# A change to a kernel

A Trainium2 kernel in raw Bass. Each change is traced through the code before it is run; then its result is given, and at the end why.

## The inputs

From the reference program:

~~~python
D_MODEL = 1024
BATCH = 1
SEQ = 256
DEPTH = 2
GRID_W = 64
CTX_LEN = 256
RET_HEADS = 4
RET_DK = 128
RET_DV = 256
RET_CHUNK = 128
RET_GAMMA_EXP0 = 5
NA_HEADS = 8
NA_DH = 64
NA_KH_MAX = 8
NA_KW = 16
FOU_GROUPS = 4
FOU_DG = 128
N_BRANCH = 3
D_FF = 2816
ROPE_BASE = 10000.0
LN_EPS = 1e-6
RET_QK_W = RET_HEADS * RET_DK
RET_V_W = RET_HEADS * RET_DV
NA_W = NA_HEADS * NA_DH
FOU_W = FOU_GROUPS * FOU_DG
SPLIT_SIZES = (RET_QK_W, RET_QK_W, RET_V_W, RET_V_W, NA_W, NA_W, NA_W, FOU_W, N_BRANCH * D_MODEL)
SPLIT_POINTS = tuple(sum(SPLIT_SIZES[:i + 1]) for i in range(len(SPLIT_SIZES) - 1))
D_IN = sum(SPLIT_SIZES)
DEEPNORM_ALPHA = (2 * DEPTH) ** 0.25
DEEPNORM_BETA = (8 * DEPTH) ** -0.25
kernel_name = 'hybrid_retention_natten_fnet_prefix_trunk'
~~~

The reference program's inputs, by name, type and shape:

~~~text
x: float32 [1, 256, 1024]
c: float32 [1, 1024]
ctx: float32 [1, 256, 1024]
c_ctx: float32 [1024]
ada_w: float32 [2, 1024, 9216]
ada_b: float32 [2, 9216]
ln_w: float32 [2, 3, 1024]
ln_b: float32 [2, 3, 1024]
ffa_w1: float32 [2, 1024, 2816]
ffa_w3: float32 [2, 1024, 2816]
ffa_w2: float32 [2, 2816, 1024]
mix_w_in: float32 [2, 1024, 8192]
ret_decay_logit: float32 [2, 2, 4]
ret_gn_w: float32 [2, 1024]
ret_gn_b: float32 [2, 1024]
ret_w_out: float32 [2, 1024, 1024]
na_rpb: float32 [2, 8, 15, 31]
na_w_out: float32 [2, 512, 1024]
fou_w_out: float32 [2, 512, 1024]
mix_w_o: float32 [2, 1024, 1024]
ffb_w1: float32 [2, 1024, 2816]
ffb_w3: float32 [2, 1024, 2816]
ffb_w2: float32 [2, 2816, 1024]
~~~

## The kernel

This version passes the check below. Parts that the changes do not touch are left out, as marked.

~~~python
import itertools
from contextlib import ExitStack
import concourse.bass as bass
from concourse import mybir
F32 = mybir.dt.float32
F32R = mybir.dt.float32r
ALU = mybir.AluOpType
ACT = mybir.ActivationFunctionType
AXX = mybir.AxisListType.X
P = 128
D = 1024
KD = D // P
SEQ = CTX = 256
TOK = SEQ + CTX
NT = TOK // P
LT = SEQ // P
DEPTH = 2
FF = 2816
KF = FF // P
GRID_W = 64
ROWS = SEQ // GRID_W
RH, DK, DV = 4, 128, 256
NH, DH = 8, 64
FG = 4
RPB_R, RPB_C = 15, 31
TAB = 128
EPS = 1e-6
ALPHA = float((2 * DEPTH) ** 0.25)
C_RQ, C_RK, C_RV, C_RG = 0, 512, 1024, 2048
C_NQ, C_NK, C_NV, C_FU, C_GT = 3072, 3584, 4096, 4608, 5120
RING = 4
TAIL = RING
UN = 1024
FFN_IT = KF // 2
SUBS = 3 * DEPTH
AR = 2
FFN_ADA = (2, 1, 1, 2, 1, 1, 0) * 3 + (0,)
N_FIRST = 2 * KD
N_FFN = FFN_IT * 4
def plan():
    at, u = {}, 0
    def put(name, n):
        nonlocal u
        at[name] = u
        u += n
    put("first", N_FIRST)
    for l in range(DEPTH):
        put(("w13", 3 * l), N_FFN)
        put(("w2", 3 * l), KF)
        put(("ret_in", l), 4 * 4)
        put(("rv", l), 8)
        put(("fu", l), 4)
        put(("na_in", l), 2 * 4)
        put(("nv", l), 4)
        put(("merge", l), 8 * 5)
        put(("wo", l), 8)
        put(("w13", 3 * l + 2), N_FFN)
        put(("w2", 3 * l + 2), KF)
    at["end"] = u
    return at
def trunk(nc, io, out):
    AT = plan()
    END = AT["end"]
    ctx = ExitStack()
    with ctx:
        def sem(name):
            return ctx.enter_context(nc.semaphore(name))
        def sb(name, shape, dt=F32, scope=ctx):
            return scope.enter_context(nc.sbuf_tensor(name, shape, dt))
        ps = ctx.enter_context(nc.psum_tensor("ps", [P, 8, 512], F32))
        x = sb("x_res", [P, NT, D])
        raw = sb("raw", [P, RING, UN])
# ... lines 73 to 93 left out
        c2 = sb("c2", [P, 2, KD])
# ... lines 95 to 101 left out
        def transition(scope):
            return (sb("lnw" + scope.tag, [P, D], scope=scope), sb("lnb" + scope.tag, [P, D], scope=scope),
                    sb("tA" + scope.tag, [P, 2, D], scope=scope), sb("tB" + scope.tag, [P, NT, D], scope=scope))
# ... lines 105 to 150 left out
        tab = nc.dram_tensor("rpb_table", [DEPTH, NH, RPB_R, TAB], F32).ap()
        loaded = [sem(f"loaded{i}") for i in range(RING)]
        w_rounded, w_split, unit_done = sem("w_rounded"), sem("w_split"), sem("unit_done")
        c_in, ident_in, const_in, pad_zero, pad_in, tab_in, dist_in, dft_in, adab_in = [
            sem(n) for n in ("c_in", "ident_in", "const_in", "pad_zero", "pad_in", "tab_in", "dist_in", "dft_in", "adab_in")]
        x_in, tables_set, c_sig, c_silu = [sem(n) for n in ("x_in", "tables_set", "c_sig", "c_silu")]
        lg_abs, lg_exp, lg_ready = sem("lg_abs"), sem("lg_exp"), sem("lg_ready")
        ada_loaded = [sem(f"ada_loaded{i}") for i in range(AR)]
        ada_step, adab_turned, adab_copied, adab_ready = [sem(n) for n in ("ada_step", "adab_turned", "adab_copied", "adab_ready")]
        gbias_in, first_mm, ada_mm, gate_ready, mods_ready = [sem(n) for n in ("gbias_in", "first_mm", "ada_mm", "gate_ready", "mods_ready")]
# ... lines 161 to 180 left out
        def tiles(i):
            return NT if i < SUBS - 2 else LT
        def htiles(i):
            return NT if i < SUBS - 1 else LT
        def post0(i):
            return sum(tiles(j) for j in range(i))
        def pre0(i):
            return sum(htiles(j) for j in range(i))
        def y0(i):
            return sum(tiles(j) - 1 for j in range(i))
        def width(i):
            return tiles(i) * P
        def mid(l):
            return TOK if l < DEPTH - 1 else SEQ
        ffns = [i for i in range(SUBS) if i % 3 != 1]
        def ff0(i):
            return KF * ffns.index(i)
        def stage0(i):
            return sum(KF if j % 3 != 1 else KD for j in range(i))
        IN_A = 28
        r_items = [[(h, s) for h in range(RH) for s in range(2 if l < DEPTH - 1 else 1)] for l in range(DEPTH)]
        n_items = [[(h, s, q) for h in range(NH) for s in range(2 if l < DEPTH - 1 else 1) for q in range(LT)]
                   for l in range(DEPTH)]
        f_items = [[(gr, s) for gr in range(FG) for s in range(2 if l < DEPTH - 1 else 1)] for l in range(DEPTH)]
        r0 = [0, len(r_items[0])]
        n0 = [0, len(n_items[0])]
        f0 = [0, len(f_items[0])]
        N_CONST = 10
        SCORE_BANKS = (0, 1, 6)
        def streams(i):
            return 2 if tiles(i) == NT else 1
        def early(l):
            return 2 // (len(r_items[l]) // RH)
        def key_n(item):
            return TOK if item[1] == 0 else CTX
        def chunks(i):
            return [(i, 2)] + ([(i + 1, 0), (i + 1, 1)] if i + 1 < SUBS else [])
        def ada0(i):
            return KD * sum(len(chunks(j)) for j in range(i))
        def gate_halves(i):
            return 2 * sum(streams(j) for j in range(i))
        def chunk_streams(s, w):
            return streams(s) if w == 2 else htiles(s) // LT
        def ada_sums(i):
            return gate_halves(i) + 2 * i
        MERGE_ADA = KD + 2
        ada_ops = list(itertools.accumulate((chunk_streams(s, w) for i in range(SUBS) for s, w in chunks(i) for _ in range(KD)),
                                            initial=0))
        def load_bias(queue, l, h):
            for r in range(ROWS):
                row = (l * NH + h) * RPB_R + 7 - r
                src = bass.AP(tab.tensor, offset=row * TAB, ap=[[1, GRID_W], [TAB, ROWS], [1, GRID_W]])
                part = (r % 2) * GRID_W
                queue.dma_start(bias[part:part + GRID_W, h % 2, r // 2, :].rearrange("p (r c) -> p r c", r=ROWS), src)\
                     .then_inc(bias_in[h % 2], 16)
        block = ctx.enter_context(nc.Block())
        @block.sync
        def _(sp):
            def unit(u, src):
                if u >= N_FIRST + RING:
                    sp.wait_ge(w_split, u - RING + 1)
                elif u >= RING:
                    sp.wait_ge(unit_done, u - RING + 1)
                s = u % RING
                k = src.shape[1]
                sp.dma_start(raw[:, s, :].rearrange("p (k n) -> p k n", k=k), src).then_inc(loaded[s], 16)
            def ada_load(i, n):
                s, w = chunks(i)[n // KD]
                kt, m = n % KD, ada0(i) + n
                if m >= AR:
                    sp.wait_ge(ada_step, ada_ops[m - AR + 1])
                sp.dma_start(araw[:, m % AR, :], io["ada_w"][s // 3, kt * P:(kt + 1) * P, bass.ds((s % 3 * 3 + w) * D, D)])\
                  .then_inc(ada_loaded[m % AR], 16)
            def gate_bias(i):
                if i:
                    sp.wait_ge(gate_ready, gate_halves(i))
                c = (i % 3 * 3 + 2) * D
                sp.dma_start(gbias[:], io["ada_b"][i // 3, c:c + D].partition_broadcast(P)).then_inc(gbias_in, 16)
            def rows(w, c0, n, k0=0, k1=KD):
                return w[k0 * P:k1 * P, bass.ds(c0, n)].rearrange("(k p) n -> p k n", p=P)
            sp.dma_start(c2[:, 0, :], io["c"].rearrange("a (k p) -> p (a k)", p=P), allow_slow_non_contiguous=True).then_inc(c_in, 16)
            sp.dma_start(c2[:, 1, :], io["c_ctx"].rearrange("(k p) -> p k", p=P), allow_slow_non_contiguous=True).then_inc(c_in, 16)
            for u in range(N_FIRST):
                unit(u, rows(io["ada_w"][0], u * P, P))
            def ln_params(i, T):
                lnw, lnb = T[0], T[1]
                if i % 3 == 1:
                    sp.wait_ge(unit_done, AT["wo", i // 3])
                elif i >= 1:
                    sp.wait_ge(ff_mul, 2 + ff0(i) + 1)
                sp.dma_start(lnw[:], io["ln_w"][i // 3, i % 3].partition_broadcast(P)).then_inc(ln_in, 16)
                sp.dma_start(lnb[:], io["ln_b"][i // 3, i % 3].partition_broadcast(P)).then_inc(ln_in, 16)
            def ffn(i):
                l, w = i // 3, "ffa" if i % 3 == 0 else "ffb"
                w1, w3, w2 = io[w + "_w1"][l], io[w + "_w3"][l], io[w + "_w2"][l]
                u = AT["w13", i]
                gate_bias(i)
                n_ada = KD * len(chunks(i))
                issued = 0
                for p in range(KF):
                    unit(u + 2 * p, rows(w1, p * P, P))
                    upto = min(n_ada, sum(FFN_ADA[:max(p - 4, 0)]) + AR)
                    for n in range(issued, upto):
                        ada_load(i, n)
                    issued = upto
                    unit(u + 2 * p + 1, rows(w3, p * P, P))
# ... lines 287 to 339 left out
            for t in range(LT):
                sp.wait_ge(x_ready, post0(SUBS - 1) + t + 1)
                sp.dma_start(out[0, t * P:(t + 1) * P, :], x[:, t, :]).then_inc(stored, 16)
            sp.wait_ge(stored, 16 * LT)
        @block.scalar
        def _(act):
            A = nc.scalar
            def rounded(u):
                if u >= END:
                    return
                s = u % RING
                act.wait_ge(loaded[s], 16 * (u // RING + 1))
                act.wait_ge(unit_done, u - RING + 1)
                A.activation(wh[:, s, :], raw[:, s, :], ACT.Copy).then_inc(w_rounded, 1)
            def norm(i, tB, u):
                def pre_scale(t):
                    act.wait_ge(pre_rstd, pre0(i) + t + 1)
                    A.activation(tB[:, t], x[:, t], ACT.Identity, scale=mv[:, 1, t, 2:3],
                                 bias=mv[:, 1, t, 3:4]).then_inc(pre_norm, 1)
                def modulate(t):
                    act.wait_ge(h_turned, pre0(i) + t + 1)
                    y = ps[:, 2 * t:2 * t + 2].rearrange("p a n -> p (a n)").rearrange("p (k n) -> p k n", k=KD)
                    s = t // LT
                    for k in range(KD):
                        ins = A.activation(tB[:, t, k * P:(k + 1) * P], y[:, k], ACT.Identity, scale=modT[:, i % 2, 1, k, s:s + 1],
                                           bias=modT[:, i % 2, 0, k, s:s + 1])
                    ins.then_inc(h_mod, 1)
                def round_h(t):
                    if t < NT - 1:
                        act.wait_ge(h_mod, (NT - 1) * i + t + 1)
                    else:
                        act.wait_ge(h_mod_last, i + 1)
                    A.activation(hh[:, :, t * P:(t + 1) * P], tB[:, t].rearrange("p (k n) -> p k n", k=KD),
                                 ACT.Copy).then_inc(h_hi, 1)
                n = htiles(i)
                if i == 0:
                    for t in range(n):
                        pre_scale(t)
                    for j in range(RING):
                        rounded(N_FIRST + j)
                else:
                    for t in range(LT):
                        pre_scale(t)
                        for j in range(2):
                            rounded(u + 2 * t + j)
                act.wait_ge(mods_ready, 2 * (i + 1))
                for t in range(LT):
                    modulate(t)
                    round_h(t)
                if i > 0:
                    for t in range(LT, n):
                        pre_scale(t)
                for t in range(LT, n):
                    if t < NT - 1:
                        modulate(t)
                    round_h(t)
            def form_b(i, u, src, n, ready, base, per):
                N = width(i)
                sh_ = (stage_m if i % 3 == 1 else stage_f)[0]
                for k0 in range(n):
                    if k0 >= TAIL:
                        rounded(u + RING + k0 - TAIL)
                    act.wait_ge(ready, base + per * (k0 + 1))
                    if k0 >= TAIL:
                        act.wait_ge(unit_done, u + k0 - TAIL + 1)
                    A.activation(sh_[:, k0 % TAIL, 0:N], src[:, k0, 0:N], ACT.Copy).then_inc(stage_hi, 1)
            def ffn(i):
                N = htiles(i) * P
                u, m = AT["w13", i], ff0(i)
                for p in range(KF):
                    v, j = u + 2 * p, p % 2
                    rounded(v + 4)
                    act.wait_ge(unit_done, v + 1)
                    act.wait_ge(ff_mul, m + p + 1)
                    A.activation(T_ffn[2][:, j, 0:N], ps[:, 2 * j, 0:N], ACT.Sigmoid).then_inc(ff_sig, 1)
                    rounded(v + 5)
                form_b(i, AT["w2", i], g, KF, ff_mul, 2 + m, 1)
            def decay(l, h):
                f, b = 2 * l * RH + h, (2 * l + 1) * RH + h
                act.wait_ge(dec_arg, RH * l + h + 1)
                if RH * l + h >= 1:
                    act.wait_ge(dec_ready, RH * l + h)
                A.activation(dec[:, h % 2, 0:2], dec[:, h % 2, 0:2], ACT.Exp)
                A.activation(dec2[:], dist[:, 2], ACT.Exp, scale=small[:, 5, f:f + 1])
                A.activation(dec[:, h % 2, 2:4], dist[:, 3], ACT.Exp, scale=small[:, 5, b:b + 1]).then_inc(dec_exp, 1)
            def retention(l):
                items, b = r_items[l], r0[l]
                per = len(items) // RH
                for h in range(1, early(l)):
                    decay(l, h)
                for t in range(len(items)):
                    act.wait_ge(r_out, b + t + 1)
                    if t >= 1:
                        act.wait_ge(r_var, b + t)
                    A.activation(rq2[:], ps[:, 4 + t % 3].rearrange("p (a n) -> p a n", a=2), ACT.Square).then_inc(r_sq, 1)
                    if t + 2 < len(items) and (t + 2) % per == 0 and (t + 2) // per >= early(l):
                        decay(l, (t + 2) // per)
# ... lines 437 to 460 left out
            def mixer(l):
                i, N = 3 * l + 1, mid(l)
                u = AT["ret_in", l]
                for j in range(16):
                    rounded(u + 4 + j)
                act.dma_start(dist[:], io["k_dist"]).then_inc(dist_in, 16)
                act.dma_start(dft_d[:], io["k_dft_d"]).then_inc(dft_in, 16)
                act.dma_start(dft_n[:], io["k_dft_n"]).then_inc(dft_in, 16)
                for p in range(4):
                    act.wait_ge(in_copied, 4 + IN_A * l + 2 * p + 2)
# ... lines 471 to 493 left out
                for t in range(NT):
                    act.wait_ge(*((nv_tile, (NT - 1) * l + t + 1) if t < NT - 1 else (unit_done, u + 4)))
                    A.copy(nv[:, t], ps[:, t]).then_inc(nv_copied, 1)
                attention(l, N)
# ... lines 498 to 500 left out
                def gate(v, mm, w):
                    act.wait_ge(unit_done, v + 2 * w + 1)
                    act.wait_ge(g_sum, 40 * l + 5 * mm + 2 * w + 1)
                    A.activation(sg[:, w, 0:N], ps[:, (0, 2, 5)[w], 0:N], ACT.Sigmoid).then_inc(g_sig, 1)
# ... lines 505 to 517 left out
            for t in range(LT):
                act.dma_start(x[:, t, :], io["x"][0, t * P:(t + 1) * P, :]).then_inc(x_in, 16)
                act.dma_start(x[:, LT + t, :], io["ctx"][0, t * P:(t + 1) * P, :]).then_inc(x_in, 16)
            act.wait_ge(c_in, 32)
            A.activation(c2s[:], c2[:], ACT.Sigmoid).then_inc(c_sig, 1)
            act.dma_start(ident[:], io["k_ident"]).then_inc(ident_in, 16)
            for l in range(DEPTH):
                act.dma_start(adarow[:, l, :], io["ada_b"][l].rearrange("(r c) -> r c", c=P)).then_inc(adab_in, 16)
            act.wait_ge(pad_zero, 1)
            for l in range(DEPTH):
                act.dma_start(pad[:, l, 48:48 + RPB_C], io["na_rpb"][l].rearrange("h r c -> (h r) c")).then_inc(pad_in, 16)
            norm(0, T_ffn[3], N_FIRST)
            for dst, name in ((flip, "k_flip"), (swap, "k_swap"), (ropeC, "k_rope_c"), (ropeS, "k_rope_s"), (wmask, "k_wmask")):
                act.dma_start(dst[:], io[name]).then_inc(const_in, 16)
            for l in range(DEPTH):
                act.dma_start(gnw[:, l, :], io["ret_gn_w"][l].rearrange("(k p) -> p k", p=P), allow_slow_non_contiguous=True).then_inc(const_in, 16)
                act.dma_start(gnb[:, l, :], io["ret_gn_b"][l].rearrange("(k p) -> p k", p=P), allow_slow_non_contiguous=True).then_inc(const_in, 16)
            act.dma_start(lgt[:], io["ret_decay_logit"].rearrange("l d h -> (l d h)").partition_broadcast(P)).then_inc(const_in, 16)
            act.wait_ge(pad_in, 16 * DEPTH)
            for l in range(DEPTH):
# ... lines 538 to 552 left out
        def _(pool):
            G = nc.gpsimd
            steps = [0]
            def link(ins):
                steps[0] += 1
                ins.then_inc(pool_step, 1)
                pool.wait_ge(pool_step, steps[0])
            def rstd(which, t, done):
                m = mv[:, which, t]
                link(G.tensor_scalar(m[:, 1:2], m[:, 1:2], EPS, None, ALU.add))
                ins = G.tensor_tensor(m[:, 2:3], m[:, 1:2], nhalf[:, 0:1], ALU.pow)
                if which == 0:
                    ins.then_inc(done, 1)
                    return
                link(ins)
                link(G.tensor_tensor(m[:, 3:4], m[:, 0:1], m[:, 2:3], ALU.mult))
                G.tensor_scalar(m[:, 3:4], m[:, 3:4], -1.0, None, ALU.mult).then_inc(done, 1)
            def norm(i, post, pre):
                npost, npre = tiles(i - 1) if post else 0, htiles(i) if pre else 0
                for t in range(max(npost, npre) + 1):
                    if t < npost:
                        pool.wait_ge(post_stat, post0(i - 1) + t + 1)
                        rstd(0, t, post_rstd)
                    if 1 <= t <= npre:
                        pool.wait_ge(pre_stat, pre0(i) + t)
                        rstd(1, t - 1, pre_rstd)
# ... lines 579 to 595 left out
        def _(dve):
            V = nc.vector
            steps = [0]
            def link(ins):
                steps[0] += 1
                ins.then_inc(dve_step, 1)
                dve.wait_ge(dve_step, steps[0])
            def f(ap):
                return ap.bitcast(F32)
            def split(u):
                if u >= END:
                    return
                dve.wait_ge(w_rounded, u + 1)
                s = u % RING
                V.tensor_tensor(wl[:, s, :], raw[:, s, :], f(wh[:, s, :]), ALU.subtract).then_inc(w_split, 1)
            def ada(i, n):
                s, w = chunks(i)[n // KD]
                kt, m = n % KD, ada0(i) + n
                dve.wait_ge(ada_loaded[m % AR], 16 * (m // AR + 1))
                for st in range(chunk_streams(s, w)):
                    c = c2[:, st, kt:kt + 1]
                    if kt == 0:
                        if m:
                            dve.wait_ge(ada_mm, ada_sums(i) + (0, gate_halves(i + 1) - gate_halves(i), gate_halves(i + 1) - gate_halves(i) + 1)[n // KD])
                        ins = V.tensor_scalar(acc[:, st], araw[:, m % AR], c, None, ALU.mult)
                    else:
                        dve.wait_ge(ada_step, ada_ops[m - 1] + st + 1)
                        ins = V.scalar_tensor_tensor(out=acc[:, st], in0=araw[:, m % AR], scalar=c, in1=acc[:, st], op0=ALU.mult, op1=ALU.add)
                    ins.then_inc(ada_step, 1)
            def take_gates(i, st, banks):
                dve.wait_ge(gbias_in, 16 * (i + 1))
                for h in range(2):
                    dve.wait_ge(ada_mm, ada_sums(i) + 2 * st + h + 1)
                    w = slice(h * 512, (h + 1) * 512)
                    V.scalar_tensor_tensor(out=gateB[:, st, w], in0=ps[:, banks[h], :], scalar=float(DV), in1=gbias[:, w], op0=ALU.mult,
                                           op1=ALU.add).then_inc(gate_ready, 1)
            def take_mods(s, w, bank, scale):
                ns = htiles(s) // LT
                c = s % 3 * 3 * KD + w * KD
                y = ps[:, bank, w * 2 * KD:(w + 1) * 2 * KD].rearrange("p (k s) -> p k s", k=KD)
                b = adaT[:, s // 3, c:c + KD].unsqueeze(2).broadcast_to([P, KD, ns])
                V.scalar_tensor_tensor(out=modT[:, s % 2, w, :, 0:ns], in0=y[:, :, 0:ns], scalar=scale, in1=b, op0=ALU.mult,
                                       op1=ALU.add).then_inc(mods_ready, 1)
            def next_mods(i, w, bank):
                dve.wait_ge(ada_mm, ada_sums(i + 1) - 1 + w)
                take_mods(i + 1, w, bank, float(DV))
            def norm(i, T, post, pre, y_done):
# ... lines 643 to 646 left out
                def stats(src, which, t, done):
                    for k in range(2):
                        ins = V.bn_stats(st[:, which, t % 2, 6 * k:6 * k + 6], src[:, k * 512:(k + 1) * 512])
                    link(ins)
                    V.bn_aggr(mv[:, which, t, 0:2], st[:, which, t % 2, 0:12]).then_inc(done, 1)
                def residual(t):
                    a = tA[:, t % 2]
                    if t < tiles(i - 1) - 1:
                        dve.wait_ge(y_tile, y0(i - 1) + t + 1)
                    else:
                        dve.wait_ge(unit_done, y_done)
                    dve.wait_ge(gate_ready, gate_halves(i))
                    link(V.scalar_tensor_tensor(out=a, in0=ps[:, 2 * t:2 * t + 2].rearrange("p a n -> p (a n)"),
                                                scalar=1.0 if (i - 1) % 3 == 1 else 0.5, in1=gateB[:, t // LT], op0=ALU.mult, op1=ALU.mult))
                    link(V.scalar_tensor_tensor(out=a, in0=x[:, t], scalar=ALPHA, in1=a, op0=ALU.mult, op1=ALU.add))
                    stats(a, 0, t, post_stat)
                def affine(t):
                    a = tA[:, t % 2]
                    dve.wait_ge(post_rstd, post0(i - 1) + t + 1)
                    link(V.scalar_tensor_tensor(out=a, in0=a, scalar=mv[:, 0, t, 0:1], in1=lnw[:], op0=ALU.subtract, op1=ALU.mult))
                    V.scalar_tensor_tensor(out=x[:, t], in0=a, scalar=mv[:, 0, t, 2:3], in1=lnb[:], op0=ALU.mult,
                                           op1=ALU.add).then_inc(x_ready, 1)
                    dve.wait_ge(x_ready, post0(i - 1) + t + 1)
                def rest(t):
                    dve.wait_ge(h_hi, pre0(i) + t + 1)
                    V.tensor_tensor(hl[:, :, t * P:(t + 1) * P], tB[:, t].rearrange("p (k n) -> p k n", k=KD),
                                    f(hh[:, :, t * P:(t + 1) * P]), ALU.subtract).then_inc(h_lo, 1)
                def modulate(t):
                    dve.wait_ge(h_turned, pre0(i) + t + 1)
                    dve.wait_ge(mods_ready, 2 * (i + 1))
                    y = ps[:, 2 * t:2 * t + 2].rearrange("p a n -> p (a n)").rearrange("p (k n) -> p k n", k=KD)
                    s = t // LT
                    for k in range(KD):
                        ins = V.tensor_scalar(tB[:, t, k * P:(k + 1) * P], y[:, k], modT[:, i % 2, 1, k, s:s + 1],
                                              modT[:, i % 2, 0, k, s:s + 1], ALU.mult, ALU.add)
                    ins.then_inc(h_mod_last, 1)
                def front(t):
                    if post:
                        affine(t)
                    if pre and t < npre:
                        stats(x[:, t], 1, t, pre_stat)
                if i == 0:
                    dve.wait_ge(x_in, 16 * NT)
                    for t in range(npre):
                        front(t)
                    dve.wait_ge(adab_turned, DEPTH)
                    V.tensor_copy(adaT[:].rearrange("p l r -> p (l r)"), ps[:, 6, 0:DEPTH * 72]).then_inc(adab_copied, 1)
                    dve.wait_ge(adab_copied, 1)
                    for l in range(DEPTH):
                        b = adaT[:, l].rearrange("p (s w k) -> p s w k", w=3, k=KD)[:, :, 1, :]
                        ins = V.tensor_scalar(b, b, 1.0, None, ALU.add)
                    link(ins)
                    for w in range(2):
                        dve.wait_ge(unit_done, (w + 1) * KD)
                        take_mods(0, w, 7 - 2 * w, 1.0)
                    for j in range(RING):
                        split(N_FIRST + j)
                    for t in range(LT):
                        rest(t)
                else:
                    u = y_done
                    residual(0)
                    residual(1)
                    front(0)
                    if npost > LT:
                        residual(2)
                    front(1)
                    if pre:
                        split(u)
                        split(u + 1)
                    if npost > LT:
                        residual(3)
                    if pre:
# ... lines 720 to 729 left out
            def form_b(i, u, src, n):
                N, b = width(i), stage0(i)
                sh_, sl_ = stage_m if i % 3 == 1 else stage_f
                for k0 in range(n):
                    if k0 >= TAIL:
                        split(u + RING + k0 - TAIL)
                    dve.wait_ge(stage_hi, b + k0 + 1)
                    V.tensor_tensor(sl_[:, k0 % TAIL, 0:N], src[:, k0, 0:N], f(sh_[:, k0 % TAIL, 0:N]), ALU.subtract).then_inc(stage_lo, 1)
            def ffn(i):
                N = htiles(i) * P
                u, m = AT["w13", i], ff0(i)
                n_ada, n = KD * len(chunks(i)), 0
                for p in range(KF):
# ... lines 743 to 748 left out
                    dve.wait_ge(ff_gate, m + p + 1)
                    dve.wait_ge(unit_done, v + 2)
                    V.tensor_tensor(g[:, p, 0:N], sgb, ps[:, 2 * j + 1, 0:N], ALU.mult).then_inc(ff_mul, 1)
                    if p == 7:
# ... lines 753 to 763 left out
            def rope(l, k):
                t = kq[:, k, 0:SEQ]
                dve.wait_ge(rope_mm, 8 * l + k + 1)
                V.tensor_tensor(rq2[:, k % 2], ps[:, 5 + k % 2, 0:SEQ], ropeS[:], ALU.mult)
                link(V.tensor_tensor(t, t, ropeC[:], ALU.mult))
                V.tensor_tensor(t, t, rq2[:, k % 2], ALU.add).then_inc(rope_done, 1)
            def dec_first(l, h):
                ff_, bb = 2 * l * RH + h, (2 * l + 1) * RH + h
                d = dec[:, h % 2, 0:2]
                link(V.tensor_scalar(d, dist[:, 0], small[:, 5, ff_:ff_ + 1], None, ALU.mult))
                V.scalar_tensor_tensor(out=d, in0=dist[:, 1], scalar=small[:, 5, bb:bb + 1], in1=d, op0=ALU.mult,
                                       op1=ALU.add).then_inc(dec_arg, 1)
            def decays(l):
                dve.wait_ge(dist_in, 16 * (l + 1))
                for h in range(early(l)):
                    dec_first(l, h)
# ... lines 780 to 795 left out
                def variance(t):
                    dve.wait_ge(r_var, b + t + 1)
                    V.tensor_scalar(rve[:, t % 2], ps[:, 7, SEQ:SEQ + LT], EPS, None, ALU.add).then_inc(r_vare, 1)
                def diagonal(t):
                    dve.wait_ge(r_rstd, b + t + 1)
                    for q in range(LT):
                        ins = V.tensor_scalar(rr[:, t % 2, q], ident[:], rve[:, t % 2, q:q + 1], float(DV), ALU.mult, ALU.mult)
                    ins.then_inc(r_diag, 1)
                def scale(t):
                    dve.wait_ge(r_spread, b + t + 1)
                    V.tensor_copy(rsp[:], ps[:, 7, 0:SEQ]).then_inc(r_taken, 1)
                    dve.wait_ge(r_taken, b + t + 1)
                    dve.wait_ge(r_sq, b + t + 1)
                    for a in range(2):
                        ins = V.tensor_tensor(ro[:, a], ps[:, 4 + t % 3, a * SEQ:(a + 1) * SEQ], rsp[:], ALU.mult)
                    ins.then_inc(r_used, 1)
                    dve.wait_ge(r_used, b + t + 1)
                def finish(t):
                    h, s = items[t]
                    for a in range(2):
                        k = 2 * h + a
                        ins = V.tensor_scalar(ro[:, a], ro[:, a], gnw[:, l, k:k + 1], gnb[:, l, k:k + 1], ALU.mult, ALU.add)
                    link(ins)
                    w = rgz[:, 2 * h:2 * h + 2, s * SEQ:(s + 1) * SEQ]
                    V.tensor_tensor(w, w, ro[:], ALU.mult).then_inc(r_fin, 1)
# ... lines 821 to 839 left out
                def invert(t):
                    dve.wait_ge(n_exp, b + t + 1)
                    if t >= 3:
                        dve.wait_ge(n_turn, b + t - 2)
                    link(V.reciprocal(nmax[:, t % 3, 3:4], nmax[:, t % 3, 2:3]))
                    V.tensor_scalar(jd[:, t % 3], flip[:] if items[t][1] == 0 else ident[:], nmax[:, t % 3, 3:4], None,
                                    ALU.mult).then_inc(n_jd, 1)
                def maximum(t):
                    h, s, q = items[t]
                    y = ps[:, SCORE_BANKS[t % 3]]
                    dve.wait_ge(n_score, b + t + 1)
                    if s == 0:
                        if q == 0:
                            dve.wait_ge(bias_masked, NH * l + h + 1)
                        link(V.tensor_tensor(y[:, 0:SEQ], y[:, 0:SEQ], bias[:, h % 2, q], ALU.add))
                    link(V.tensor_reduce(nmax[:, t % 3, 0:1], y[:, 0:key_n(items[t])], AXX, ALU.max))
                    V.tensor_scalar(nmax[:, t % 3, 1:2], nmax[:, t % 3, 0:1], -1.0, None, ALU.mult).then_inc(n_max, 1)
# ... lines 857 to 867 left out
            def copy_in(dst, u, idx):
                dve.wait_ge(unit_done, u + 1)
                V.tensor_copy(dst, ps[:, idx % 4, 0:dst.shape[-1]]).then_inc(in_copied, 1)
            def mixer(l):
# ... lines 872 to 890 left out
                for t in range(NT):
                    if t < NT - 1:
                        dve.wait_ge(rv_tile, (NT - 1) * l + t + 1)
                    else:
                        dve.wait_ge(unit_done, u + KD)
                    y = ps[:, 2 * t:2 * t + 2].rearrange("p a n -> p (a n)").rearrange("p (h n) -> p h n", h=RH)
                    m = vmean[:, t % 2]
                    link(V.tensor_reduce(m, y, AXX, ALU.add))
                    link(V.tensor_scalar(m, m, 1.0 / DV, None, ALU.mult))
                    V.tensor_tensor(rv[:, t].rearrange("p (h n) -> p h n", h=RH), y,
                                    m.unsqueeze(2).broadcast_to([P, RH, DV]), ALU.subtract).then_inc(rv_copied, 1)
                retention(l)
                for j in range(4):
# ... lines 904 to 921 left out
                for j in range(4):
                    split(u + 4 + j + 4)
                    dve.wait_ge(unit_done, u + 4 + j + 1)
                    d = nkq[:, 1, j]
                    ins = V.tensor_scalar(d[:, 0:SEQ].rearrange("p (r c) -> p r c", c=GRID_W)[:, :, ::-1],
# ... lines 927 to 942 left out
                for mm in range(KD):
                    v, q = u + 5 * mm, 5 + 40 * l + 5 * mm
                    z = rgz[:, mm, 0:N]
                    def gated(w, out, bank, uu):
                        dve.wait_ge(g_sig, 3 + 24 * l + 3 * mm + w + 1)
                        dve.wait_ge(unit_done, v + uu)
                        V.tensor_tensor(out, sg[:, w, 0:N], ps[:, bank, 0:N], ALU.mult).then_inc(g_sum, 1)
                    split(v + 4)
# ... lines 951 to 957 left out
                        gated(w, sg[:, w, 0:N], bank, 4)
                        dve.wait_ge(g_sum, q + 2 + 2 * n)
                        V.tensor_tensor(z, z, sg[:, w, 0:N], ALU.add).then_inc(g_sum, 1)
                        dve.wait_ge(g_sum, q + 3 + 2 * n)
                    if mm == 3:
                        next_mods(i, 0, 6)
                    if mm == 7:
                        next_mods(i, 1, 7)
                    else:
                        for n in range(2):
                            ada(i, MERGE_ADA + 2 * mm + n)
                form_b(i, AT["wo", l], rgz, KD)
            dve.sem_inc(ff_mul, 2)
            dve.sem_inc(in_copied, 4)
            dve.sem_inc(g_sum, 5)
            dve.sem_inc(w_split, N_FIRST)
            dve.wait_ge(c_sig, 1)
            V.tensor_tensor(c2[:], c2[:], c2s[:], ALU.mult).then_inc(c_silu, 1)
            norm(0, T_ffn, False, True, 0)
            dve.wait_ge(lg_exp, 1)
            link(V.tensor_scalar(small[:, 2], small[:, 1], 2.0, None, ALU.add))
            link(V.reciprocal(small[:, 3], small[:, 2]))
            link(V.tensor_tensor(small[:, 2], small[:, 1], small[:, 3], ALU.mult))
            link(V.tensor_tensor(small[:, 3], small[:, 2], small[:, 2], ALU.mult))
            link(V.tensor_scalar(small[:, 4], small[:, 3], 1.0 / 15, None, ALU.mult))
            for c in (13, 11, 9, 7, 5, 3):
                link(V.scalar_tensor_tensor(out=small[:, 4], in0=small[:, 4], scalar=1.0 / c, in1=small[:, 3],
                                            op0=ALU.add, op1=ALU.mult))
            link(V.tensor_scalar(small[:, 4], small[:, 4], 1.0, -2.0, ALU.add, ALU.mult))
            link(V.tensor_tensor(small[:, 4], small[:, 4], small[:, 2], ALU.mult))
            V.scalar_tensor_tensor(out=small[:, 5], in0=lgt[:], scalar=0.0, in1=small[:, 4], op0=ALU.min,
                                   op1=ALU.add).then_inc(lg_ready, 1)
            dve.wait_ge(lg_ready, 1)
            for l in range(DEPTH):
                ffn(3 * l)
                norm(3 * l + 1, T_ffn, True, True, AT["ret_in", l])
                mixer(l)
                norm(3 * l + 2, T_mix, True, True, AT["w13", 3 * l + 2])
                ffn(3 * l + 2)
                norm(3 * l + 3, T_ffn, True, 3 * l + 3 < SUBS, AT["w13", 3 * l + 3] if 3 * l + 3 < SUBS else END)
        @block.tensor
        def _(pe):
            T = nc.tensor
            def three(out, a, b, start, stop):
                T.matmul(out, a[0], b[0], start=start, stop=False)
                T.matmul(out, a[0], b[1], start=False, stop=False)
                return T.matmul(out, a[1], b[0], start=False, stop=stop)
            def ready(u):
                pe.wait_ge(w_split, u + 1)
            def form_a(u, bank, src, n, kts=KD, row=0, last=True, n0=0):
                s = u % RING
                if row == 0:
                    ready(u)
                for kt in range(kts):
                    c = (row + kt) * P
                    ins = three(ps[:, bank, n0:n], (wh[:, s, c:c + P], wl[:, s, c:c + P]),
                                (src[0][:, kt, n0:n], src[1][:, kt, n0:n]), kt == 0, kt == kts - 1)
                if last:
                    ins.then_inc(unit_done, 1)
            def first(u):
                s, w, k = u % RING, u // KD, u % KD
                pe.wait_ge(loaded[s], 16 * (u // RING + 1))
                c = 2 * (w * KD + k)
                for kt in range(KD):
                    ins = T.matmul(ps[:, 7 - 2 * w, c:c + 2], raw[:, s, kt * P:(kt + 1) * P], c2[:, :, kt], start=kt == 0, stop=kt == KD - 1)
                ins.then_inc(unit_done, 1)
            def ada_gates(i, st, banks):
                pe.wait_ge(ada_step, ada_ops[ada0(i) + KD])
                for h in range(2):
                    T.matmul(ps[:, banks[h], :], mean256[:], acc[:, st, h * 512:(h + 1) * 512], start=True, stop=True).then_inc(ada_mm, 1)
            def ada_mods(i, w, bank):
                pe.wait_ge(ada_step, ada_ops[ada0(i) + (w + 2) * KD])
                for k in range(KD):
                    for st in range(htiles(i + 1) // LT):
                        c = 2 * (w * KD + k) + st
                        ins = T.matmul(ps[:, bank, c:c + 1], acc[:, st, k * P:(k + 1) * P], mean256[:, 0:1], start=True, stop=True)
                ins.then_inc(ada_mm, 1)
            def turn(i, t):
                tB = (T_mix if i % 3 == 2 else T_ffn)[3]
                pe.wait_ge(pre_norm, pre0(i) + t + 1)
                for k in range(KD):
                    ins = T.transpose(ps[:, 2 * t + k // 4, (k % 4) * P:(k % 4 + 1) * P], tB[:, t, k * P:(k + 1) * P], ident[:])
                ins.then_inc(h_turned, 1)
            def begin(i, units):
                if i:
                    turn(i, 0)
                    turn(i, 1)
                pe.wait_ge(h_lo, pre0(i) + LT)
                if htiles(i) == LT:
                    for u, bank in units:
# ... lines 1048 to 1057 left out
            def form_b(i, u, n, made, count):
                b = stage0(i)
                sh_, sl_ = stage_m if i % 3 == 1 else stage_f
                def product(k0, t, first=False, last=False):
                    s = (u + k0) % RING
                    a = (sh_[:, k0 % TAIL, t * P:(t + 1) * P], sl_[:, k0 % TAIL, t * P:(t + 1) * P])
                    for h in range(2):
                        w = slice(h * 512, (h + 1) * 512)
                        ins = three(ps[:, 2 * t + h, :], a, (wh[:, s, w], wl[:, s, w]), first, last)
                    return ins
                def staged(k0):
                    pe.wait_ge(w_split, u + k0 + 1)
                    pe.wait_ge(stage_lo, b + k0 + 1)
                staged(0)
                late = (0, 1) if i % 3 != 1 else (2, 3)
                for t in [t for t in range(tiles(i)) if t not in late] + [t for t in range(tiles(i)) if t in late]:
                    if t == late[0]:
                        pe.wait_ge(made, count)
                    ins = product(0, t, first=True)
                ins.then_inc(unit_done, 1)
                for k0 in range(1, n - TAIL):
                    staged(k0)
                    for t in range(tiles(i)):
                        ins = product(k0, t)
                    ins.then_inc(unit_done, 1)
                for t in range(tiles(i)):
                    for k0 in range(n - TAIL, n):
# ... lines 1085 to 1087 left out
                        if t == tiles(i) - 1:
                            ins.then_inc(unit_done, 1)
                        elif k0 == n - 1:
                            ins.then_inc(y_tile, 1)
            def ffn(i):
# ... lines 1093 to 1095 left out
                for p in range(KF):
# ... lines 1097 to 1104 left out
                    if i + 1 < SUBS and p == 13:
                        pe.wait_ge(gate_ready, gate_halves(i + 1))
                        ada_mods(i, 0, 4)
                    if i + 1 < SUBS and p == 20:
                        ada_mods(i, 1, 5)
                pe.wait_ge(gate_ready, gate_halves(i + 1))
                if i + 1 < SUBS:
                    pe.wait_ge(mods_ready, 2 * (i + 2))
                form_b(i, AT["w2", i], KF, ff_mul, 2 + m + KF)
            def token_form(u, n, width_, tile_done, between={}):
                kt_per = UN // width_
                def product(k, t):
                    s = (u + k) % RING
                    for kk in range(kt_per):
                        kt = k * kt_per + kk
                        a = (hh[:, kt, t * P:(t + 1) * P], hl[:, kt, t * P:(t + 1) * P])
                        for h in range(width_ // 512):
                            w = slice(kk * 512 + h * 512, kk * 512 + (h + 1) * 512)
                            ins = three(ps[:, t * (width_ // 512) + h, :], a, (wh[:, s, w], wl[:, s, w]),
                                        kt == 0, kt == KD - 1)
                    return ins
                for k in range(n - TAIL):
                    ready(u + k)
                    for t in range(NT):
                        ins = product(k, t)
                    ins.then_inc(unit_done, 1)
                for t in range(NT):
                    for k in range(n - TAIL, n):
# ... lines 1133 to 1135 left out
                        if t == NT - 1:
                            ins.then_inc(unit_done, 1)
                        elif k == n - 1:
                            ins.then_inc(tile_done, 1)
# ... lines 1140 to 1143 left out
                def scores(t):
                    h, s = items[t]
                    if t >= 2:
                        pe.wait_ge(r_prob, b + t - 1)
                    for j, kt in enumerate(range(NT) if s == 0 else range(LT, NT)):
                        ins = T.matmul(ps[:, 2 * (t % 2) + j // 2, (j % 2) * SEQ:(j % 2 + 1) * SEQ],
                                       kq[:, h, kt * P:(kt + 1) * P], kq[:, 4 + h, s * SEQ:(s + 1) * SEQ],
                                       start=True, stop=True)
                    ins.then_inc(r_score, 1)
                def values(t):
                    h, s = items[t]
                    pe.wait_ge(r_prob, b + t + 1)
                    if t >= 3:
                        pe.wait_ge(r_used, b + t - 2)
                    kts = list(range(NT) if s == 0 else range(LT, NT))
                    for a in range(2):
                        for j, kt in enumerate(kts):
                            c = h * DV + a * P
                            ins = T.matmul(ps[:, 4 + t % 3, a * SEQ:(a + 1) * SEQ], rv[:, kt, c:c + P], rp[:, t % 2, j],
                                           start=j == 0, stop=j == len(kts) - 1)
                    ins.then_inc(r_out, 1)
                def variance(t):
                    pe.wait_ge(r_sq, b + t + 1)
                    if t >= 1:
                        pe.wait_ge(r_taken, b + t)
                    for q in range(LT):
                        for a in range(2):
                            ins = T.matmul(ps[:, 7, SEQ + q:SEQ + q + 1], rq2[:, a, q * P:(q + 1) * P], mean256[:, 0:1],
                                           start=a == 0, stop=a == 1)
                    ins.then_inc(r_var, 1)
                def spread(t):
                    pe.wait_ge(r_diag, b + t + 1)
                    T.matmul(ps[:, 7, 0:SEQ], mean256[:], rr[:, t % 2].rearrange("p q n -> p (q n)"), start=True, stop=True)\
                     .then_inc(r_spread, 1)
# ... lines 1178 to 1196 left out
                def scores(t):
                    h, s, q = items[t]
                    if t >= 3:
                        pe.wait_ge(n_exp, b + t - 2)
                    p0 = DH * (h % 2)
                    c = s * SEQ + q * P
                    T.matmul(ps[:, SCORE_BANKS[t % 3], 0:key_n(items[t])], nkq[p0:p0 + DH, 1, h // 2, c:c + P],
                             nkq[p0:p0 + DH, 0, h // 2, s * SEQ:TOK], start=True, stop=True).then_inc(n_score, 1)
                def turned(t):
                    pe.wait_ge(n_jd, b + t + 1)
                    if t >= 2:
                        pe.wait_ge(n_turnc, b + t - 1)
                    for j in range(key_n(items[t]) // P):
                        w = slice(j * P, (j + 1) * P)
                        ins = T.matmul(ps[:, 2 + t % 2, w], prob[:, t % 3, w], jd[:, t % 3], start=True, stop=True)
                    ins.then_inc(n_turn, 1)
                def values(t):
                    h, s, q = items[t]
                    pr = h // 2
                    pe.wait_ge(n_turnc, b + t + 1)
                    if t % (2 * per) == 0 and pr >= 2:
                        pe.wait_ge(n_lo, 4 * l + pr - 1)
                    p0, c = DH * (h % 2), s * SEQ + q * P
                    kts = list(range(NT) if s == 0 else range(LT, NT))
                    for j, kt in enumerate(kts):
                        ins = T.matmul(ps[p0:p0 + DH, 4 + pr % 2, c:c + P], nv[:, kt, h * DH:(h + 1) * DH],
                                       probT[:, t % 2, j * P:(j + 1) * P], start=j == 0, stop=j == len(kts) - 1)
                    ins.then_inc(n_out, 1)
# ... lines 1225 to 1231 left out
            def mixer(l):
                i, N, src = 3 * l + 1, mid(l), (hh, hl)
                c0 = IN_A * l + 1
                def inputs(u, idx, n, fresh=True):
                    for j in range(4):
                        if j or fresh:
                            pe.wait_ge(in_copied, c0 + idx + j)
                            form_a(u + j, j, src, n)
                        if KD < idx + j < 2 * KD:
                            rope(idx + j - KD - 1)
                def rope(k):
                    pe.wait_ge(in_copied, c0 + 3 + KD + k + 1)
                    if k >= 2:
                        pe.wait_ge(rope_done, 8 * l + k - 1)
                    T.matmul(ps[:, 5 + k % 2, 0:SEQ], swap[:], kq[:, k, 0:SEQ], start=True, stop=True).then_inc(rope_mm, 1)
# ... lines 1247 to 1294 left out
                pe.wait_ge(nv_copied, NT * (l + 1))
                pe.wait_ge(gate_ready, gate_halves(i + 1))
                attention(l)
                u = AT["merge", l]
# ... lines 1299 to 1314 left out
                        pe.wait_ge(n_lo, 4 * (l + 1))
                    form_a(v + 3, 3, (ah, al), N, kts=4, last=False)
                    form_a(v + 3, 4, (fh, fl), N, kts=4, row=4)
                    pe.wait_ge(g_sig, sgn + 3)
                    form_a(v + 4, 5, src, N)
                pe.wait_ge(mods_ready, 2 * (i + 2))
                form_b(i, AT["wo", l], KD, g_sum, 5 + 40 * (l + 1))
            pe.wait_ge(c_silu, 1)
            for u in range(RING):
                first(u)
            pe.wait_ge(ident_in, 16)
            pe.wait_ge(adab_in, 16 * DEPTH)
            for l in range(DEPTH):
                T.transpose(ps[:, 6, l * 72:(l + 1) * 72], adarow[:, l, :], ident[0:72, 0:72]).then_inc(adab_turned, 1)
            for u in range(RING, N_FIRST):
                first(u)
            turn(0, 0)
            turn(0, 1)
            pe.wait_ge(mods_ready, 2)
            pe.wait_ge(adab_copied, 1)
            turn(0, 2)
            turn(0, 3)
            for l in range(DEPTH):
                ffn(3 * l)
                mixer(l)
                ffn(3 * l + 2)
def constants():
    import numpy as np
    f32 = np.float32
    k = {"k_ident": np.eye(P, dtype=f32)}
    flip = np.zeros((P, P), f32)
    for r in range(P // GRID_W):
        for c in range(GRID_W):
            flip[r * GRID_W + GRID_W - 1 - c, r * GRID_W + c] = 1
    k["k_flip"] = flip
    swap = np.zeros((P, P), f32)
    C, S = np.zeros((P, SEQ), f32), np.zeros((P, SEQ), f32)
# ... lines 1352 to 1382 left out
_INS = ['x', 'c', 'ctx', 'c_ctx', 'ada_w', 'ada_b', 'ln_w', 'ln_b', 'ffa_w1', 'ffa_w3', 'ffa_w2', 'mix_w_in',
        'ret_decay_logit', 'ret_gn_w', 'ret_gn_b', 'ret_w_out', 'na_rpb', 'mix_w_o',
        'ffb_w1', 'ffb_w3', 'ffb_w2']
def kernel(**inputs):
# ... lines 1387 to 1390 left out
    arrays, io = {}, {}
    both = [("na_fou_w_out", np.concatenate([inputs["na_w_out"], inputs["fou_w_out"]], axis=1))]
    for name, a in [(n, inputs[n]) for n in _INS] + both + list(constants().items()):
        a = np.ascontiguousarray(a)
        arrays[f"in_{name}"] = a
        io[name] = nc.dram_tensor(f"in_{name}", a.shape, mybir.dt.from_np(a.dtype), kind="ExternalInput").ap()
    out = nc.dram_tensor("out_0", (1, SEQ, D), F32, kind="ExternalOutput").ap()
# ... lines 1398 to 1401 left out
~~~

## The check

Each version is built for the chip and then run in the instruction-level simulator with its race detector on. The run must end, and the outputs must be finite and agree with the reference within bounds. A version can fail by a data race, a semaphore race, a deadlock, NaN or inf, wrong values, a read of memory that it has not written, or a refusal by the build. The simulator fills memory that was never written with NaN and refuses most reads of bytes that still belong to an earlier tile.

## Change 1, to the kernel above

~~~diff
--- before.py
+++ after.py
@@ -35,7 +35,7 @@
 SUBS = 3 * DEPTH
 AR = 2
 FFN_ADA = (2, 1, 1, 2, 1, 1, 0) * 3 + (0,)
-N_FIRST = 2 * KD
+N_FIRST = KD
 N_FFN = FFN_IT * 4
 def plan():
     at, u = {}, 0
@@ -214,17 +214,19 @@
         def key_n(item):
             return TOK if item[1] == 0 else CTX
         def chunks(i):
+            if i < 0:
+                return [(0, 0)]
             return [(i, 2)] + ([(i + 1, 0), (i + 1, 1)] if i + 1 < SUBS else [])
         def ada0(i):
-            return KD * sum(len(chunks(j)) for j in range(i))
+            return KD * sum(len(chunks(j)) for j in range(-1, i))
         def gate_halves(i):
             return 2 * sum(streams(j) for j in range(i))
         def chunk_streams(s, w):
             return streams(s) if w == 2 else htiles(s) // LT
         def ada_sums(i):
-            return gate_halves(i) + 2 * i
+            return 1 + gate_halves(i) + 2 * i
         MERGE_ADA = KD + 2
-        ada_ops = list(itertools.accumulate((chunk_streams(s, w) for i in range(SUBS) for s, w in chunks(i) for _ in range(KD)),
+        ada_ops = list(itertools.accumulate((chunk_streams(s, w) for i in range(-1, SUBS) for s, w in chunks(i) for _ in range(KD)),
                                             initial=0))
         def load_bias(queue, l, h):
             for r in range(ROWS):
@@ -261,7 +263,8 @@
             sp.dma_start(c2[:, 0, :], io["c"].rearrange("a (k p) -> p (a k)", p=P), allow_slow_non_contiguous=True).then_inc(c_in, 16)
             sp.dma_start(c2[:, 1, :], io["c_ctx"].rearrange("(k p) -> p k", p=P), allow_slow_non_contiguous=True).then_inc(c_in, 16)
             for u in range(N_FIRST):
-                unit(u, rows(io["ada_w"][0], u * P, P))
+                ada_load(-1, u)
+                unit(u, rows(io["ada_w"][0], D + u * P, P))
             def ln_params(i, T):
                 lnw, lnb = T[0], T[1]
                 if i % 3 == 1:
@@ -686,9 +689,13 @@
                     if pre and t < npre:
                         stats(x[:, t], 1, t, pre_stat)
                 if i == 0:
+                    ada(-1, 0)
                     dve.wait_ge(x_in, 16 * NT)
                     for t in range(npre):
                         front(t)
+                        ada(-1, 1 + t)
+                    for n in range(1 + npre, KD):
+                        ada(-1, n)
                     dve.wait_ge(adab_turned, DEPTH)
                     V.tensor_copy(adaT[:].rearrange("p l r -> p (l r)"), ps[:, 6, 0:DEPTH * 72]).then_inc(adab_copied, 1)
                     dve.wait_ge(adab_copied, 1)
@@ -696,9 +703,10 @@
                         b = adaT[:, l].rearrange("p (s w k) -> p s w k", w=3, k=KD)[:, :, 1, :]
                         ins = V.tensor_scalar(b, b, 1.0, None, ALU.add)
                     link(ins)
-                    for w in range(2):
-                        dve.wait_ge(unit_done, (w + 1) * KD)
-                        take_mods(0, w, 7 - 2 * w, 1.0)
+                    dve.wait_ge(unit_done, N_FIRST)
+                    take_mods(0, 1, 5, 1.0)
+                    dve.wait_ge(ada_mm, 1)
+                    take_mods(0, 0, 7, float(DV))
                     for j in range(RING):
                         split(N_FIRST + j)
                     for t in range(LT):
@@ -973,6 +981,7 @@
             dve.sem_inc(w_split, N_FIRST)
             dve.wait_ge(c_sig, 1)
             V.tensor_tensor(c2[:], c2[:], c2s[:], ALU.mult).then_inc(c_silu, 1)
+            dve.wait_ge(c_silu, 1)
             norm(0, T_ffn, False, True, 0)
             dve.wait_ge(lg_exp, 1)
             link(V.tensor_scalar(small[:, 2], small[:, 1], 2.0, None, ALU.add))
@@ -1015,18 +1024,18 @@
                 if last:
                     ins.then_inc(unit_done, 1)
             def first(u):
-                s, w, k = u % RING, u // KD, u % KD
+                s = u % RING
                 pe.wait_ge(loaded[s], 16 * (u // RING + 1))
-                c = 2 * (w * KD + k)
+                c = 2 * (KD + u)
                 for kt in range(KD):
-                    ins = T.matmul(ps[:, 7 - 2 * w, c:c + 2], raw[:, s, kt * P:(kt + 1) * P], c2[:, :, kt], start=kt == 0, stop=kt == KD - 1)
+                    ins = T.matmul(ps[:, 5, c:c + 2], raw[:, s, kt * P:(kt + 1) * P], c2[:, :, kt], start=kt == 0, stop=kt == KD - 1)
                 ins.then_inc(unit_done, 1)
             def ada_gates(i, st, banks):
                 pe.wait_ge(ada_step, ada_ops[ada0(i) + KD])
                 for h in range(2):
                     T.matmul(ps[:, banks[h], :], mean256[:], acc[:, st, h * 512:(h + 1) * 512], start=True, stop=True).then_inc(ada_mm, 1)
             def ada_mods(i, w, bank):
-                pe.wait_ge(ada_step, ada_ops[ada0(i) + (w + 2) * KD])
+                pe.wait_ge(ada_step, ada_ops[ada0(i) + (w + (2 if i >= 0 else 1)) * KD])
                 for k in range(KD):
                     for st in range(htiles(i + 1) // LT):
                         c = 2 * (w * KD + k) + st
@@ -1330,6 +1339,7 @@
                 first(u)
             turn(0, 0)
             turn(0, 1)
+            ada_mods(-1, 0, 7)
             pe.wait_ge(mods_ready, 2)
             pe.wait_ge(adab_copied, 1)
             turn(0, 2)
~~~

### Trace

1. Hunks in the diff's order.
- `N_FIRST` 16 → 8: touches `plan()`, unit numbers, ring `raw`/`wh`/`wl`, and semaphores `unit_done`, `w_split`, `loaded`.
- `chunks(-1) = [(0, 0)]`; `ada0`, `ada_ops` start at -1; `ada_sums` gains 1: touches the thresholds of `ada_step`, `ada_mm`, `ada_loaded`.
- SP prologue: `ada_load(-1, u)` into `araw`, and the units now read columns from D.
- DVE `norm(0)`: eight `ada(-1, n)` calls into `acc`; then `take_mods(0, 1, 5, 1.0)` and `take_mods(0, 0, 7, float(DV))`.
- DVE main: a wait on `c_silu`.
- PE `first`: bank 5 only, columns 2*(8+u). `ada_mods`: index base for i = -1.
- PE main: `ada_mods(-1, 0, 7)` after `turn(0, 1)`.

2. Ring numbering. 8 is a multiple of RING = 4, so unit 8 sits in slot 0 and waits `loaded[0] >= 48`; units 0, 4, 8 supply 16 each. `unit(4)` waits `unit_done >= 1`. Units 8..11 take the `elif` with 5..8, so each raw slot has been read by `first(4..7)`. Unit 12 takes the first arm: `w_split >= 9`. DVE adds `N_FIRST` = 8 up front and `split(8)` makes 9, so slot 0 is free of its DVE reader. `rounded(8)` waits `unit_done >= 5`. The starting increment of `w_rounded` is in the left-out lines; `split(8)` wants 9, which needs an offset of 8. The printed sibling is written with `N_FIRST`; the hidden one cannot be checked.

3. `ada_ops`. `chunk_streams(0, 0)` = htiles(0)//LT = 2, so `ada_ops[k]` = 2k for k up to 8, and `ada_ops[8]` = 16. `ada0(-1)` sums an empty range: 0. `ada0(0)` = 8. The later offsets all move by 8 in both `ada0` and the list, so they stay matched.

4. `araw` slots. `ada_load(-1, 2)`: m = 2, slot 0, waits `ada_step >= ada_ops[1]` = 2, both ops of m = 0. m = 7: waits `ada_ops[6]` = 12, both ops of m = 5, slot 1. `ada_load(0, 0)`: m = 8, waits `ada_ops[7]` = 14, covering m = 6. DVE waits `ada_loaded[m % 2] >= 16 * (m // 2 + 1)`: m = 7 wants 64 after four loads in slot 1. Could two in-flight DMAs share one count? The next load of a slot is issued only after the DVE op that had waited on the previous one, so no. The full 16 per DMA is what the Trainium skill's DMA page requires before data counts as landed.

5. `acc` chain. `ada(-1, 0)`: m = 0, no `ada_mm` wait, and `acc` has no earlier printed reader. Two `tensor_scalar` ops give `ada_step` 2. `ada(-1, 1)`: st 0 waits 0+0+1 = 1, st 1 waits 2: the producers of `acc[:, 0]` and `acc[:, 1]`. n = 7: m = 7, waits `ada_ops[6]`+1 = 13 and 14. The calls made are n = 0, then 1..4 in the loop (npre = 4), then `range(5, 8)`: eight in all, once each.

6. Is `c2` ready for DVE? The product is written in place with `c_silu`; the VectorE page says the drain does not make a same-engine read after write safe. The added `dve.wait_ge(c_silu, 1)` precedes `norm(0)`, so the `[P, 1]` scalars are fresh. This closes.

7. Values. The load takes columns (0*3+0)*D, rows kt*P, the shift matrix, and `c2[:, st, kt]` holds c[kt*128+p]. `acc` sums kt; the matmul against `mean256[:, 0:1]` sums partitions divided by 256, as its existing use with `float(DV)` implies; `take_mods(0, 0, 7, float(DV))` multiplies by 256. `ada_mods` writes c = 2k+st, 0..15 of bank 7, and `take_mods` w = 0 reads 0:16. `first` writes columns 16..31 of bank 5 from ada_w columns D+u*128, the scale half; w = 1 reads 16:32. The +1 on `adaT` covers w = 1 only and is linked before. All line up.

8. Does `ada_mods(-1)` see complete sums? It waits `ada_ops[0 + (0+1)*8]` = 16: all eight rows, both streams. For i ≥ 0 the index is unchanged.

9. `ada_mm` counts. `ada_mods(-1)` makes 1. `ada(0, 0)` has m = 8, so it waits `ada_sums(0)` = 1: PE has read `acc` before it is rewritten. `take_gates(0, 0)` waits 2 and 3 for the two halves; stream 1 waits 4 and 5. `ada(0, 8)` waits 1+4 = 5; `ada_mods(0, 0)` makes 6; `ada(0, 16)` waits 1+4+1 = 6. `next_mods(0, 0)`: `ada_sums(1)` = 1+4+2 = 7, minus 1 = 6; w = 1 waits 7. In a middle trip, i = 2: halves 8, sum 13; the increments so far are 1+8+4 = 13. At i = 5 `chunks` has one entry and only gates follow. The increments come from PE alone.

10. PSUM banks. PE transposes into bank 6, `first` fills bank 5, `turn(0, 0)` and `turn(0, 1)` use 0..3, `ada_mods(-1)` uses 7. DVE reads 6 after `adab_turned`, 5 after `unit_done >= 8` (last `first` complete), 7 after `ada_mm >= 1`. `turn(0, 2)` writes 4, 5 and `turn(0, 3)` writes 6, 7 only after `mods_ready >= 2` and `adab_copied`. Both mods reads finish first. ACT touches 0..3 after `h_turned`; its modulate of tile 2 follows `turn(0, 2)`. By the PSUM page a bank shared by two engines must be ordered, and every pair here is. The single-matmul start groups in bank 7 accumulate nothing across each other, so clearing bits is harmless.

11. Is there a cycle? DVE needs `c_silu`, araw loads and x. SP's load of m = 2 needs DVE's `ada(-1, 0)`, which is placed before `x_in` and needs only load 0. SP's `unit(4)` needs `first(0)`, which needs `c_silu` and unit 0. PE passes its ident and adab waits, fed by ACT DMAs issued after `c_sig`. `turn(0, 0)` needs `pre_norm` ← `pre_rstd` ← `pre_stat`; these come from the fronts, whose interleaved ada steps need loads up to m = 4. SP's loads 5, 6 and 7 follow `unit(4)`..`unit(6)`, which need `first(0..2)`. PE finishes `first(7)` before the turns. DVE's wait on `ada_mm` needs `ada_mods(-1)`, placed before PE waits on `mods_ready`. ACT's `rounded(8..11)` need SP units 8..11; SP's ffn issues 8, then loads m = 8 and 9 (14 and 16 of `ada_step`), then 9 on. No cycle.

12. `mean256` at its new early read. Its writer is in left-out lines. Its former first PE use was inside ffn. The new use follows `turn(0, 1)`, hence `pre_norm >= 2`, hence Pool's `pre_rstd`, which itself read `nhalf`. If Pool sets both tables before that, the chain covers it; the printed lines do not show this. Whether `acc` or `araw` shares space with a start-up buffer such as `adarow` is hidden too.

13. Nothing printed breaks: counts, banks, slots and scales agree. The riskiest new access is PE's read of `acc` and `mean256` in `ada_mods(-1, 0, 7)`; `acc` is closed by the wait for 16, while `mean256` rests on the chain through `pre_norm`. The forecast is a pass, with a race or unwritten read on `mean256` as the main residual.

Verdict before the run: it passes the check (chance of passing: 84 in 100).

### Result

The version passed the check. It also gave the right result on a Trainium2 chip.

## Why change 1 passed

A near version deadlocked:

~~~text
DeadlockException: Deadlock detected!
simulate(): machine quiescent with 59 timeline(s) still parked — deadlock:
  core 0 I-1346: parked on SemWait { wait: SyncWait { sync_type: semaphore, id: 133, ant_name: Some("mods_ready"), wait_mode: sem_ge_imm, wait_value: Some(2), wait_reg: None }, receive_overhead_ns: 4 }
  core 0 I-4101: parked on SemWait { wait: SyncWait { sync_type: semaphore, id: 136, ant_name: Some("post_stat"), wait_mode: sem_ge_imm, wait_value: Some(1), wait_reg: None }, receive_overhead_ns: 35 }
[cut]
~~~

From that version to this one:

~~~diff
--- before.py
+++ after.py
@@ -1036,5 +1036,5 @@
                     T.matmul(ps[:, banks[h], :], mean256[:], acc[:, st, h * 512:(h + 1) * 512], start=True, stop=True).then_inc(ada_mm, 1)
             def ada_mods(i, w, bank):
-                pe.wait_ge(ada_step, ada_ops[ada0(i) + (w + 2) * KD])
+                pe.wait_ge(ada_step, ada_ops[ada0(i) + (w + (2 if i >= 0 else 1)) * KD])
                 for k in range(KD):
                     for st in range(htiles(i + 1) // LT):
~~~

The riskiest point is the new call `ada_mods(-1, 0, 7)`. It must wait for exactly the sums that DVE can finish before DVE itself needs its result. The line `pe.wait_ge(ada_step, ada_ops[ada0(i) + (w + (2 if i >= 0 else 1)) * KD])` gives `ada_ops[8]` = 16, the eight rows for two streams that `norm(0)` performs.

The near version used `(w + 2) * KD`, so `ada_ops[16]` = 32. It counted a gate chunk that `chunks(-1)` does not have. The next 16 steps belong to `ada(0, n)` in `ffn(0)`, which DVE reaches only after `dve.wait_ge(ada_mm, 1)`, and that increment is PE's. `mods_ready` stays at 1, from `take_mods(0, 1, 5, 1.0)`.

The message fits: I-1346, parked on `mods_ready` 2, is likely ACT's wait in `norm`, since PE would stop earlier on `ada_step`. I-4101, on `post_stat` 1, is likely Pool in `norm(1)`, starved by DVE. The printed part of the message does not show the waits on `ada_step` and `ada_mm`. The deciding rule comes from the code: the threshold must be reachable by increments placed before the waiter's own dependants.

The trace in hindsight. The forecast was right. Step 8 decided it, with `ada_ops[0 + (0+1)*8]` = 16, and step 11 placed that increment chain outside any cycle. A recount gives 16 for the eight rows, 14 and 16 for loads m = 8 and 9, and `ada_mm` at 1, 6 and 13 in the places named. Step 2 left the starting value of `w_rounded` open, and step 12 left the writer of `mean256` and any shared space of `acc` or `araw` open, both on left-out lines. The pass in the checker, with its race detector, settles these for the simulator. The right result on the chip agrees with them but does not by itself prove the order.

To carry over. When a prologue entry with fewer chunks is added to a shared prefix-sum schedule, recompute every threshold for that index and check that the increments it wants are issued before anything that depends on the waiter.
